# A change to a kernel

A Trainium2 kernel in raw Bass. Each change is traced through the code before it is run; then its result is given, and at the end why.

## The inputs

From the reference program:

~~~python
D_MODEL = 1024
BATCH = 1
SEQ = 1024
DEPTH = 2
GRID_W = 64
CTX_LEN = 256
CONV_W = 3
EPS = 1e-6
SC_CH = 512
FT_CH = 512
FT_GROUPS = 4
FT_GROUP_CH = FT_CH // FT_GROUPS
EVEN_IN = 3 * SC_CH + FT_CH
EVEN_OUT = SC_CH + FT_CH
ATT_HEADS = 8
ATT_KV_HEADS = 2
ATT_GROUP = ATT_HEADS // ATT_KV_HEADS
HEAD_DIM = 64
ATT_SCALE = HEAD_DIM ** -0.5
WINDOW = 128
BLOCK = 128
ROPE_THETA = 10000.0
ML_HEADS = 4
ML_QK_DIM = 64
ML_V_DIM = 128
ML_CHUNK = 64
ATT_Q = ATT_HEADS * HEAD_DIM
ATT_KV = ATT_KV_HEADS * HEAD_DIM
ML_QK = ML_HEADS * ML_QK_DIM
ML_V = ML_HEADS * ML_V_DIM
ODD_IN = ATT_Q + 2 * ATT_KV + 2 * ML_QK + 2 * ML_V + 4 * ML_HEADS
ODD_OUT = ATT_Q + ML_V
D_FF = 2816
N_EVEN = (DEPTH + 1) // 2
N_ODD = DEPTH // 2
kernel_name = "hybrid_conv_fourier_swa_mlstm_dit"
_drawn_inputs = setup_inputs
def setup_inputs(seed: int = 0) -> dict:
    key = jax.random.key(seed)
    ks = jax.random.split(key, 20)
    nrm = lambda k, shape, scale: jax.random.normal(k, shape, jnp.float32) * scale
    return {
        "x": nrm(ks[0], (BATCH, SEQ, D_MODEL), 1.0),
        "c": nrm(ks[1], (BATCH, D_MODEL), 1.0),
        "ctx": nrm(ks[2], (BATCH, CTX_LEN, D_MODEL), 1.0),
        "c_ctx": nrm(ks[3], (D_MODEL,), 1.0),
        "ada_w": nrm(ks[4], (DEPTH, D_MODEL, 6 * D_MODEL), 0.5 * D_MODEL ** -0.5),
        "ada_b": nrm(ks[5], (DEPTH, 6 * D_MODEL), 0.02),
        "norm_g": 1.0 + nrm(ks[6], (DEPTH, 2, D_MODEL), 0.02),
        "even_w_in": nrm(ks[7], (N_EVEN, D_MODEL, EVEN_IN), D_MODEL ** -0.5),
        "even_conv": nrm(ks[8], (N_EVEN, CONV_W, SC_CH), CONV_W ** -0.5),
        "even_w_out": nrm(ks[9], (N_EVEN, EVEN_OUT, D_MODEL), EVEN_OUT ** -0.5),
        "odd_w_in": nrm(ks[10], (N_ODD, D_MODEL, ODD_IN), D_MODEL ** -0.5),
        "odd_gate_b": jnp.array([0.0, 3.0, 0.0, 3.0], jnp.float32)[None, :, None] + nrm(ks[11], (N_ODD, 4, ML_HEADS), 0.1),
        "odd_q_g": 1.0 + nrm(ks[12], (N_ODD, HEAD_DIM), 0.02),
        "odd_k_g": 1.0 + nrm(ks[13], (N_ODD, HEAD_DIM), 0.02),
        "odd_sink": nrm(ks[14], (N_ODD, ATT_HEADS), 0.5),
        "odd_w_out": nrm(ks[15], (N_ODD, ODD_OUT, D_MODEL), ODD_OUT ** -0.5),
        "ffn_w_up": nrm(ks[16], (DEPTH, D_MODEL, 2 * D_FF), D_MODEL ** -0.5),
        "ffn_conv": nrm(ks[17], (DEPTH, CONV_W, D_FF), CONV_W ** -0.5),
        "ffn_w_down": nrm(ks[18], (DEPTH, D_FF, D_MODEL), D_FF ** -0.5),
    }
def setup_inputs(seed=0):
    import zlib
    import numpy as np
    out = dict(_drawn_inputs(seed))
    spreads = {}
    factors = {'odd_q_g': 8.0, 'odd_k_g': 8.0, 'odd_sink': 8.0}
    for name, (base, spread) in spreads.items():
        noise = np.random.default_rng([zlib.crc32(name.encode()), seed]).standard_normal(out[name].shape)
        drawn = base * np.exp(spread * noise) if base else spread * noise
        out[name] = __import__('jax').numpy.asarray(drawn.astype(out[name].dtype))
    for name, factor in factors.items():
        out[name] = (out[name] * factor).astype(out[name].dtype)
    return out
~~~

## The kernel

This version passes the check below. Parts that the changes do not touch are left out, as marked.

~~~python
import math
from contextlib import ExitStack
import numpy as np
import concourse.bass as bass
from concourse import mybir
F32 = mybir.dt.float32
F32R = mybir.dt.float32r
ALU = mybir.AluOpType
ACT = mybir.ActivationFunctionType
AX = mybir.AxisListType
P = 128
DM, KT = 1024, 8
SEQ, CTX = 1024, 256
TOK = SEQ + CTX
NT = TOK // P
BLOCKS = [(0, 512, 0), (512, 512, 0), (1024, 256, 1)]
# ... lines 17 to 21 left out
def program(nc, a):
    es = ExitStack()
    with es:
        def sb(name, shape, dt=F32, stack=None):
            return (stack or es).enter_context(nc.sbuf_tensor(name, shape, dt))
        def sem(name):
            return es.enter_context(nc.semaphore(name))
# ... lines 29 to 37 left out
        gcol = sb("gcol", [P, 30, 8])
# ... lines 39 to 45 left out
        den = sb("den", [P, 2, 4, 2])
# ... lines 47 to 85 left out
        with so:
# ... lines 87 to 93 left out
            with ExitStack() as s2:
# ... lines 95 to 99 left out
                with ExitStack() as s3:
                    kA = sb("kA", [P, TOK], F32, s3)
                    vAt = sb("vAt", [P, 12, P], F32, s3)
                    G = sb("G", [P, TOK], F32, s3)
# ... lines 104 to 111 left out
                with ExitStack() as s3:
                    C = sb("C", [P, 4, 129], F32, s3)
# ... lines 114 to 116 left out
                    XE = sb("XE", [P, 2, 4, P], F32, s3)
                    WT = sb("WT", [P, 2, 4, P], F32, s3)
# ... lines 119 to 137 left out
            with ExitStack() as s2:
                R_rst = sb("R_rst", [P, TOK], F32, s2)
                R_fl = sb("R_fl", [P, TOK], F32, s2)
                R_b = sb("R_b", [P, TOK], F32, s2)
                R_del = sb("R_del", [P, TOK], F32, s2)
                sb("fill6", [P, 4 * TOK], F32, s2)
                R_a = sb("R_a", [P, TOK], F32, s2)
                R_m = sb("R_m", [P, TOK], F32, s2)
                kMt = sb("kMt", [P, NT, 256], F32, s2)
        hsum = qA[:, :, :].rearrange("p a b -> p (a b)").rearrange("p (c v) -> p c v", c=8)
        COS, SIN = rtab[:, 0:1024], rtab[:, 1024:2048]
        ROT, BD = rtab[:, 2048:2176], rtab[:, 2176:2304]
        PS = es.enter_context(nc.psum_tensor("PS", [P, 8, 512], F32))
# ... lines 151 to 245 left out
        def ffn_loads(sp, F):
# ... lines 247 to 249 left out
            def one(j, n, dst, view):
                sp.wait_ge(s_lo, j - 1)
                slot = (F.sp + n) % 2
                sp.dma_start(dst[slot], view).then_inc(s_stage[slot], 16)
            one(F.job, 0, st3, up_view(0))
            st2 = [stage[:, s, :] for s in range(2)]
            with sp.Fori(0, PAIRS) as i:
                j = i * 6 + (F.job + 1)
                one(j, 1, st3, up_view(i * 256 + DFF))
                one(j + 1, 2, st3, up_view(i * 256 + P))
                one(j + 2, 3, st3, up_view(i * 256 + (DFF + P)))
                one(j + 3, 4, st2, down[bass.ds(i * 256, P), :])
# ... lines 262 to 271 stand in the diff
                for q, (wt, ht) in enumerate(((w_hi, h_hi), (w_hi, h_lo), (w_lo, h_hi))):
                    last = nc.tensor.matmul(PS[:, bank, 0:w], wt[:, wslot, k, :], ht[:, k, c0:c0 + w],
                                            start=(k == 0 and q == 0), stop=(k == KT - 1 and q == 2))
            last.then_inc(s_proj, 1)
# ... lines 276 to 327 left out
        def norm_cols(pe, q, n):
            c0, w, _ = BLOCKS[n]
# ... lines 330 to 365 left out
        def fourier_pe(pe, g, stage):
# ... lines 367 to 374 left out
            if stage < 2:
# ... lines 376 to 378 left out
                for j in range(5):
                    c0 = j * P if j < 4 else (516 if stage == 0 else 512)
                    dst = PS[:, 6, j * P:(j + 1) * P] if j < 4 else PS[:, 7, 0:P]
# ... lines 382 to 404 left out
        DOWN_BANK = (6, 7, 2)
        def ffn_pe(pe, F, ada_from=None):
# ... lines 407 to 417 left out
            def down(i, last=False):
# ... lines 419 to 422 left out
                for o in range(KT):
                    for n in range(nb):
                        c = o * nb + n
                        c0, w, _ = F.blocks[n]
# ... lines 427 to 430 left out
                        for f in range(2):
                            for wt, at_ in ((d_hi, a_hi), (d_hi, a_lo), (d_lo, a_hi)):
                                ins = nc.tensor.matmul(PS[:, DOWN_BANK[n], 0:w], wt[:, f, o * P:(o + 1) * P],
                                                       at_[:, f, c0:c0 + w], start=(mm == 0), stop=(mm == 5))
                                mm += 1
                        ins.then_inc(s_down, 1)
# ... lines 437 to 472 left out
            for c in range(KT * nb):
                n, o = divmod(c, KT)
                c0, w, _ = F.blocks[n]
# ... lines 476 to 479 left out
                for f in range(2):
                    for q, (wt, at_) in enumerate(((d_hi, a_hi), (d_hi, a_lo), (d_lo, a_hi))):
                        ins = nc.tensor.matmul(PS[:, c % 3, 0:w], wt[:, f, o * P:(o + 1) * P],
# ... lines 483 to 494 left out
        def hi_job(act, j, dst, used=None, slot=None, count=None):
# ... lines 496 to 506 left out
        def sq_act(act, q, k, n):
            c0, w, _ = BLOCKS[n]
# ... lines 509 to 568 left out
        def ffn_act(act, F, ada_from=None):
# ... lines 570 to 582 left out
            def gate(i, half, after=None):
                if not (isinstance(i, int) and i * 2 + F.fc0 + half == 0):
                    act.wait_ge(s_fc, i * 2 + (F.fc0 + half))
                for n in range(nb):
                    c0, w, _ = F.blocks[n]
# ... lines 588 to 598 left out
            def a_half(i, half):
                if half == 0 and not isinstance(i, int):
                    act.wait_ge(s_down, i * (KT * nb) + F.down)
                for n in range(nb):
                    c0, w, _ = F.blocks[n]
# ... lines 604 to 646 left out
        def chain(dve, ins):
            vn[0] += 1
            ins.then_inc(s_v, 1)
            dve.wait_ge(s_v, vn[0])
        def lo_job(dve, j, wslot):
            dve.wait_ge(s_hi, j + 1)
            nc.vector.tensor_tensor(w_lo[:, wslot, :, :], st3[j % 2], w_hi[:, wslot, :, :].bitcast(F32),
                                    ALU.subtract).then_inc(s_lo, 1)
        def ada_write(dve, j, slot=None, m=None):
            slot = j % 2 if slot is None else slot
            dve.wait_ge(s_asel, j + 1)
            if isinstance(j, int):
                dst, b = mod[:, j, :], cols[:, j:j + 1]
            else:
                dst, b = mod[:, bass.ds(j, 1), :], cols[:, bass.ds(j, 1)]
# ... lines 662 to 672 left out
        def sum_vec(dve, q, k, n):
            c0, w, _ = BLOCKS[n]
# ... lines 675 to 715 left out
        def fold(dve, u, e, o, half, last=False):
            nc.vector.tensor_copy(e[:, 0:half + 1:half], u[:, 0:half + 1:half])
            nc.vector.tensor_tensor(e[:, 1:half], u[:, 1:half], u[:, 2 * half - 1:half:-1], ALU.add)
            ins = nc.vector.tensor_tensor(o[:, 1:half], u[:, 1:half], u[:, 2 * half - 1:half:-1], ALU.subtract)
# ... lines 720 to 727 left out
        def fourier_vec(dve, g, last):
            y = Y[:, 4 + g, :]
            if not last:
# ... lines 731 to 733 left out
                nc.vector.tensor_tensor(y[:, 1023:512:-1], PS[:, 6, 1:512], QS[:, 1:512], ALU.add).then_inc(s_fy, 1)
# ... lines 735 to 738 left out
            nc.vector.tensor_tensor(y[:, 1279:1152:-1], PS[:, 6, 1:P], QS[:, 513:640], ALU.add).then_inc(s_fy, 1)
# ... lines 740 to 747 left out
        def add_residual(dve, bank, o, c0, w, gate_):
            nc.vector.scalar_tensor_tensor(X[:, o, c0:c0 + w], PS[:, bank, 0:w], gate_, X[:, o, c0:c0 + w],
                                           ALU.mult, ALU.add).then_inc(s_res, 1)
        def ffn_vec(dve, F, ada_from=None):
# ... lines 752 to 763 left out
            def conv(i, half):
# ... lines 765 to 768 left out
                for t_ in range(3):
                    tap = cols[:, bass.ds(f + (taps + FT * t_), 1)]
                    src = fpad[:, t_:t_ + F.cw]
                    if t_ == 0:
                        ins = nc.vector.tensor_scalar(fcv[:, 0:F.cw], src, tap, None, ALU.mult)
                    else:
                        ins = nc.vector.scalar_tensor_tensor(fcv[:, 0:F.cw], src, tap, fcv[:, 0:F.cw], ALU.mult, ALU.add)
                    if t_ < 2:
                        ins.then_inc(s_v, 1)
                        dve.wait_ge(s_v, i * 4 + (F.v0 + 2 * half + t_ + 1))
                    else:
                        ins.then_inc(s_fc, 1)
            def product(i, half):
                dve.wait_ge(s_fs, i * 2 + (F.fc0 + half + 1))
                for n in range(nb):
                    c0, w, _ = F.blocks[n]
# ... lines 785 to 789 left out
                    nc.vector.tensor_tensor(fcv[:, s0:s0 + w], fcv[:, s0:s0 + w], PS[:, 3 + n, 0:w],
                                            ALU.mult).then_inc(s_fp, 1)
            def product_lo(i, half):
                for n in range(nb):
                    c0, w, _ = F.blocks[n]
# ... lines 795 to 859 left out
        NODD = len(odd_tiles)
        J_ODD = J_FFN0 + 6 * PAIRS + 1
        odd_job = [J_ODD + n if n < 2 else J_ODD + n - 1 for n in range(NODD)]
        odd_job[2] = None
        J_OUT1 = J_ODD + NODD - 1
# ... lines 865 to 871 left out
        LAT = BLOCKS[:2]
# ... lines 873 to 908 left out
        s_O = sem("attention_out_ready")
        s_yA = sem("attention_hi")
        s_yV = sem("attention_lo")
        s_att = sem("attention_chain")
# ... lines 913 to 919 stand in the diff
        s_gt = sem("gate_rows_transposed")
        s_gc = sem("gate_columns_copied")
        s_mA = sem("mlstm_scores_ready")
        s_mB = sem("mlstm_exponents_made")
        s_mC = sem("mlstm_exponentiated")
        s_mD = sem("mlstm_weights_made")
        s_mE = sem("mlstm_out_ready")
        s_wv = sem("mlstm_values_weighted")
        s_mF = sem("mlstm_out_read")
        s_fT = sem("mlstm_out_transposed")
        s_fm = sem("mlstm_gated")
        s_fhi = sem("mlstm_mix_hi")
        s_flo = sem("mlstm_mix_lo")
# ... lines 933 to 939 left out
        def achain(act, ins):
            an[0] += 1
            ins.then_inc(s_act, 1)
# ... lines 943 to 947 left out
        def layer1_loads(sp):
# ... lines 949 to 970 left out
            sp.wait_ge(s_yV, 8)
            sp.dma_start(sel[:, :, :], a["row_select"]).then_inc(s_rst, 16)
            sp.dma_start(mm_mask[:, :, :], a["mlstm_masks"]).then_inc(s_rst, 16)
            for o in range(KT):
                if o == 2:
                    sp.wait_ge(s_flo, 8)
# ... lines 977 to 990 left out
        def layer1_pool(gp):
            for n, (dst, src) in enumerate((
# ... lines 993 to 995 left out
                gp.dma_start(dst, src).then_inc(s_small, 16)
# ... lines 997 to 1008 left out
            for u, (src, c0, _, _) in enumerate(rope_units):
                if u >= 2:
                    gp.wait_ge(s_rd, u - 1)
                gp.tensor_tensor(rt[u % 2][:, :], src, COS[:, c0:c0 + 512], ALU.mult).then_inc(s_rc, 1)
# ... lines 1013 to 1021 left out
            def block_copies(b, first):
# ... lines 1023 to 1032 left out
                if not first:
                    gp.wait_ge(s_ex, b * 16)
                gp.tensor_copy(rq_s[:, :, :], rq[:, 0:2, bass.ds(b * 8, 8)]).then_inc(s_slr, 1)
                if not first:
                    gp.wait_ge(s_O, b * 4)
                gp.tensor_copy(v_s[:, 0:3, :], vAt[:, bass.ds(b, 3), :]).then_inc(s_slv, 1)
            block_copies(0, True)
            with gp.Fori(1, 8) as b:
                block_copies(b, False)
# ... lines 1042 to 1047 stand in the diff
            for n in range(2, NODD):
                if odd_job[n] is None:
                    pe.wait_ge(s_gll, 1)
                else:
                    pe.wait_ge(s_lo, odd_job[n] + 1)
                for b in range(odd_nb[n]):
                    pe.wait_ge(s_pevA, PEV_ODD + odd_cum[n - 2] + min(b + 1, odd_nb[n - 2]))
                    block_mm(pe, BLOCKS[b], 3 * (n % 2) + b, (n + 1) % 2)
                if pend is not None:
# ... lines 1057 to 1068 left out
                pend = (n, V_TILES.index(n)) if n in V_TILES else None
            rope_pe(pe)
            att_pe(pe, 0, True)
            with pe.Fori(1, 8) as i:
                att_pe(pe, i, False)
            mlstm_pe(pe)
            for o in range(KT):
# ... lines 1076 to 1089 stand in the diff
            ffn_pe(pe, F1)
            for t in range(8):
                for half in range(2):
                    g = 2 * t + half
# ... lines 1094 to 1102 left out
        V_TILES = [n for n, (k, _) in enumerate(odd_tiles) if k in ("va", "vm")]
# ... lines 1104 to 1120 left out
        def rope_pe(pe):
# ... lines 1122 to 1124 left out
            for u, (src, c0, _, t) in enumerate(rope_units):
# ... lines 1126 to 1131 left out
                nc.tensor.matmul(PS[:, u % 2, :], ROT if t is None else rotg[:, :], src, start=True, stop=True).then_inc(s_ro, 1)
# ... lines 1133 to 1139 left out
        def att_pe(pe, i, first):
# ... lines 1141 to 1153 left out
            def outputs(g):
# ... lines 1155 to 1157 left out
                if g == 0:
                    pe.wait_ge(s_slv, i + 1)
                    if not first:
                        pe.wait_ge(s_yV, i)
# ... lines 1162 to 1168 left out
            for u in range(8):
# ... lines 1170 to 1172 left out
                if not (first and u < 2):
                    pe.wait_ge(s_pcA, i * 8 + (u - 1))
                if not (first and u < 1):
                    pe.wait_ge(s_pcV, i * 8 + u)
                for t in range(5):
                    dst = PS[:, 4 + u % 2, t * P:(t + 1) * P] if t < 4 else PS[:, 6, (u % 2) * P:(u % 2 + 1) * P]
                    last = nc.tensor.transpose(dst, pr[:, u % 3, t * P:(t + 1) * P], ident[:, :])
# ... lines 1180 to 1182 left out
            outputs(3)
        m_units = []
        for st_ in range(10):
            m_units.append((0, 8 + st_ if st_ < 2 else st_ - 2, st_ >= 2))
# ... lines 1187 to 1192 stand in the diff
            pe.wait_ge(s_yV, 8)
            for g in range(5):
                if g >= 3:
                    pe.wait_ge(s_gc, g - 2)
# ... lines 1197 to 1201 left out
            srcs = [R_a, R_fl, R_del]
# ... lines 1203 to 1214 left out
            pe.wait_ge(s_zr, 2)
# ... lines 1216 to 1225 left out
            for what, n in order:
                if what == "F":
                    c, at_ = finals[n]
                    pe.wait_ge(s_mF, at_ + 1)
                    if n:
                        pe.wait_ge(s_fm, n)
# ... lines 1232 to 1235 left out
                d, c, _ = m_units[n]
                o = m_out.index(n) if n in m_out else None
                if what == "A":
                    if o:
                        pe.wait_ge(s_mD, 2 * o)
# ... lines 1241 to 1248 left out
                    for h in range(4):
                        last = nc.tensor.matmul(PS[:, 2, h * P:(h + 1) * P], sel[:, 4 * d + h, :], R_b[:, cs], start=True, stop=True)
                    last.then_inc(s_mA, 1)
                else:
# ... lines 1253 to 1258 stand in the diff
                        pe.wait_ge(s_mF, n - 1)
                        for h in range(4):
                            r0 = 64 * (h % 2)
                            dst = PS[:, nb0 + h % 2, (h // 2) * 129:(h // 2 + 1) * 129]
                            nc.tensor.matmul(dst, WT[:, d, h, :], vMt[:, c, h, :], start=True, stop=False)
                            nc.tensor.matmul(dst, qt[r0:r0 + 64, d, h // 2, :], C[r0:r0 + 64, 2 * d + h // 2, :], start=False, stop=True)
                    for h in range(4):
                        r0 = 64 * (h % 2)
                        last = nc.tensor.matmul(PS[r0:r0 + 64, nb0 + h // 2, 258:387], kMt[:, c, h * 64:h * 64 + 64],
# ... lines 1268 to 1270 left out
            pe.wait_ge(s_mF, MF_END)
            pe.wait_ge(s_fm, 7)
            for h in range(4):
                last = nc.tensor.transpose(PS[:, 7, h * P:(h + 1) * P], hsum[:, c, h * P:(h + 1) * P], ident[:, :])
            last.then_inc(s_fT, 1)
        def layer1_act(act):
# ... lines 1277 to 1279 left out
            for n, (kind, t) in enumerate(odd_tiles):
                if 1 <= n and n + 1 < NODD:
                    used = PR_ODD + (5 if n == 1 else odd_cum[n])
                    if odd_job[n + 1] is None:
                        act.wait_ge(s_gw, 8 * 16)
                        act.wait_ge(s_proj, used)
                        nc.scalar.activation(w_hi[:, n % 2, :, :], gw[:, :, :], ACT.Copy).then_inc(s_ghl, 1)
# ... lines 1287 to 1290 left out
                for b in range(odd_nb[n]):
                    c0, w, _ = BLOCKS[b]
                    if b == 0 and n in (4, 6, 8):
# ... lines 1294 to 1296 left out
                        nc.scalar.activation(kt[:, 0:w_], PS[:, 7, 0:w_], ACT.Sqrt, bias=eps_t[:, 0:1], scale=1.0 / 64).then_inc(s_kr, 1)
# ... lines 1298 to 1311 left out
                    if n in V_TILES and V_TILES.index(n) and b == 0:
                        act.wait_ge(s_vt, 3 * V_TILES.index(n))
                    act.wait_ge(s_proj, PR_ODD + (2 * b + n + 1 if n < 2 else odd_cum[n] + b + 1))
                    src = PS[:, 3 * (n % 2) + b, 0:w]
                    if kind == "g":
                        ins = nc.scalar.activation(G[:, c0:c0 + w], src, ACT.Identity, bias=gate_b[:, 0:1])
                    elif kind == "om":
                        ins = nc.scalar.activation(oM[:, t, c0:c0 + w], src, ACT.Sigmoid)
                    elif kind == "km":
                        ins = nc.scalar.activation(kM[:, t, c0:c0 + w], src, ACT.Copy, scale=0.125)
                    else:
                        dst = {"ka": kA[:, c0:c0 + w], "qa": qA[:, t, c0:c0 + w] if b < 2 else None, "va": vtmp[:, c0:c0 + w],
                               "vm": vtmp[:, c0:c0 + w], "qm": qM[:, t % 2, c0:c0 + w] if b < 2 else None}[kind]
                        ins = nc.scalar.activation(dst, src, ACT.Copy)
                    ins.then_inc(s_pevA, 1)
            act.wait_ge(s_proj, PR_OUT1)
            act.wait_ge(s_pevA, PEV_ODD + odd_cum[-1])
            for u, (src, _, _, t) in enumerate(rope_units[2:]):
# ... lines 1330 to 1333 left out
            nc.scalar.activation(rq[:, 2, :], PS[:, 2, 0:64], ACT.Sqrt, bias=eps_t[:, 0:1], scale=1.0 / 64).then_inc(s_rr, 1)
            att_act(act, 0, True)
            act.wait_ge(s_rd, 10)
            achain(act, nc.scalar.activation(lnr[64:128, :], G[64:128, :], ACT.Abs))
            achain(act, nc.scalar.activation(lnr[64:128, :], lnr[64:128, :], ACT.Exp, scale=-1.0))
            nc.scalar.activation(lnr[64:128, :], lnr[64:128, :], ACT.Ln, bias=ones[64:128, 0:1]).then_inc(s_g1, 1)
            with act.Fori(1, 8) as i:
# ... lines 1341 to 1350 stand in the diff
                    sq_act(act, 3, o, n)
            root_act(act, 3, 0)
            root_act(act, 3, 1)
            h_act(act, 3, 0, {3: lambda: hi_job(act, F1.job + 1, w_hi[:, 1 - F1.ws, :, :], PR_FFN1)})
            h_act(act, 3, 1)
            ffn_act(act, F1)
            for g in range(0, 16, 2):
                act.wait_ge(s_oT, g + 1)
                nc.scalar.activation(out_tm[:, g // 2, 0:512], PS[:, g % 6, :], ACT.Copy).then_inc(s_ocA, 1)
        def out_hi(act, o):
            j = J_OUT1 + o
            act.wait_ge(s_wo[j % 2], 32 * (sum(1 for x in range(o + 1) if (J_OUT1 + x) % 2 == j % 2)))
            hi_job(act, j, w_hi[:, o % 2, :, :], PR_OUT1 - odd_nb[-1] if o == 0 else PR_OUT1 + 2 * (o - 1))
        def att_act(act, i, first):
# ... lines 1365 to 1373 left out
            for u in range(8):
                act.wait_ge(s_pt, i * 8 + (u + 1))
                g = u // 2
                if not (first and g < 2):
                    act.wait_ge(s_O, i * 4 + (g - 1))
                nc.scalar.activation(pT[:, g % 2, 0:4, (u % 2) * P:(u % 2 + 1) * P],
                                     PS[:, 4 + u % 2, :].rearrange("p (t q) -> p t q", t=4), ACT.Copy).then_inc(s_pcA, 1)
                if u + 2 < 8:
                    exps(u + 2)
        def att_hi(act, i):
            act.wait_ge(s_O, i * 4)
            nc.scalar.activation(h_hi[:, 0:4, bass.ds(i * P - P, P)], PS[:, 7, :].rearrange("p (j q) -> p j q", j=4),
                                 ACT.Copy).then_inc(s_yA, 1)
        def mlstm_act(act):
            act.wait_ge(s_yV, 8)
            for g in range(5):
                act.wait_ge(s_gt, g + 1)
                for q in range(4):
# ... lines 1392 to 1401 stand in the diff
                if g < 4:
                    cnt = 8 if g < 3 else 6
                    src = PS[:, g % 2, 0:cnt * 64].rearrange("p (s d r) -> p s d r", s=cnt, d=2)[:, :, :, 0:4]
                    nc.scalar.activation(gcol[:, 8 * g:8 * g + cnt, :].rearrange("p s (d r) -> p s d r", d=2), src,
                                         ACT.Copy).then_inc(s_gc, 1)
                else:
                    nc.scalar.activation(dec_bc[:, :, :], PS[:, 2, 0:40].rearrange("p (d c) -> p d c", d=4), ACT.Copy).then_inc(s_gc, 1)
            act.wait_ge(s_gc, 10)
            def values(n):
                d, c, _ = m_units[n]
                if n >= 2:
                    act.wait_ge(s_mE, n - 1)
                for h in range(4):
                    nc.scalar.activation(wv[:, d, h, :], vMt[:, c, h, :], ACT.Copy,
                                         scale=gcol[:, 10 + c, 4 * d + h:4 * d + h + 1]).then_inc(s_wv, 1)
            act.wait_ge(s_ones, 5)
            def final_hi(i):
                c = finals[i][0]
                act.wait_ge(s_fm, i + 1)
                nc.scalar.activation(h_hi[:, 4:8, c * P:(c + 1) * P], gated(c), ACT.Copy).then_inc(s_fhi, 1)
            for n in range(len(m_units) + 1):
                for i, (_, at_) in enumerate(finals):
                    if at_ + 3 == n:
                        final_hi(i)
                if n < len(m_units):
                    d, c, out = m_units[n]
                    values(n)
                    if out:
# ... lines 1430 to 1435 stand in the diff
        def gated(c):
            return hsum[:, c, :].rearrange("p (h t) -> p h t", h=4)
        def layer1_vec(dve):
            for n in range(3):
# ... lines 1440 to 1445 left out
            for n in range(1, NODD):
                if n + 1 < NODD and odd_job[n + 1] is None:
# ... lines 1448 to 1452 left out
                if n in (4, 6, 8):
# ... lines 1454 to 1457 left out
                    nc.vector.scalar_tensor_tensor(kA[:, k0:k0 + w_], kA[:, k0:k0 + w_], head_g[:, 1:2], kt[:, 0:w_],
                                                   ALU.mult, ALU.mult).then_inc(s_kn, 1)
                if n - 1 in V_TILES:
                    q = V_TILES.index(n - 1)
                    for g, (t0, cnt) in enumerate(V_GROUPS):
                        dve.wait_ge(s_vt, 3 * q + g + 1)
                        src = PS[:, 6 + (3 * q + g) % 2, 0:cnt * P].rearrange("p (t c) -> p t c", t=cnt)
                        if q == 0:
                            r0 = (1, 5, 10)[g]
                            dst = vAt[:, r0:r0 + cnt, :]
                        else:
                            dst = vMt[:, t0:t0 + cnt, q - 1, 0:P]
                        nc.vector.tensor_copy(dst, src).then_inc(s_vc, 1)
# ... lines 1471 to 1475 left out
            nc.vector.tensor_scalar(rotg[:, :], ROT, head_g[:, 0:1], None, ALU.mult).then_inc(s_rg, 1)
            chain(dve, nc.vector.tensor_scalar(nsink[:, :], sink[:, :], -1.0, None, ALU.mult))
            for u, (_, c0, dst, t) in enumerate(rope_units):
# ... lines 1479 to 1483 left out
                if t is None:
                    nc.vector.tensor_tensor(dst, rt[u % 2][:, :], rt[2][:, :], ALU.add).then_inc(s_rd, 1)
                else:
                    dve.wait_ge(s_rq, u - 1)
                    nc.vector.scalar_tensor_tensor(dst, rt[u % 2][:, :], head_g[:, 0:1], rt[2][:, :], ALU.mult, ALU.add).then_inc(s_rd, 1)
            dve.wait_ge(s_rr, 1)
            chain(dve, nc.vector.reciprocal(rq[:, 1, :], rq[:, 2, :]))
            nc.vector.tensor_scalar(rq[:, 0, :], rq[:, 1, :], 0.125, None, ALU.mult).then_inc(s_ri, 1)
            dve.wait_ge(s_ri, 1)
            nc.vector.tensor_scalar(rq[:, 1, :], rq[:, 0, :], -1.0, None, ALU.mult).then_inc(s_ri, 1)
            dve.wait_ge(s_amk, 16)
            att_vec(dve, 0, 0, True)
            with dve.Fori(1, 7) as i:
                att_vec(dve, i, 1, False)
            att_vec(dve, 7, 2, False)
# ... lines 1499 to 1508 stand in the diff
                    if o == 0 and n == 0:
                        dve.wait_ge(s_back, 32)
                    dve.wait_ge(s_proj, PR_OUT1 + 2 * o + n + 1)
# ... lines 1512 to 1517 left out
            h_vec(dve, 3, 0, {6: lambda: lo_job(dve, F1.job + 1, 1 - F1.ws)})
# ... lines 1519 to 1523 left out
        def att_vec(dve, i, var, first):
            def top(u):
# ... lines 1526 to 1534 left out
                nc.vector.tensor_tensor_reduce(out=pr[:, u % 3, :].rearrange("p (c k) -> p c k", c=2),
                                               in0=PS[:, 2 * (u % 2):2 * (u % 2) + 2, 0:320],
                                               in1=amask[:, var, :].rearrange("p (c k) -> p c k", c=2),
                                               scale=1.0, scalar=-3.0e38, op0=ALU.add, op1=ALU.max,
                                               accum_out=st8[:, u, 0:1]).then_inc(s_att, 1)
                dve.wait_ge(s_att, i * 24 + att_n(u, 0))
                nc.vector.tensor_scalar(st8[:, u, 1:2], st8[:, u, 0:1], rq_s[:, 1, u:u + 1], nsink[:, u:u + 1],
                                        ALU.mult, ALU.min).then_inc(s_nm, 1)
# ... lines 1543 to 1548 left out
            for u in range(8):
                dve.wait_ge(s_ex, i * 16 + (2 * u + 2))
                nc.vector.tensor_tensor(st8[:, u, 4:5], st8[:, u, 3:4], st8[:, u, 2:3], ALU.add).then_inc(s_att, 1)
                dve.wait_ge(s_att, i * 24 + att_n(u, 1))
                nc.vector.reciprocal(st8[:, u, 5:6], st8[:, u, 4:5]).then_inc(s_att, 1)
                dve.wait_ge(s_att, i * 24 + att_n(u, 2))
                nc.vector.tensor_scalar(pr[:, u % 3, :], pr[:, u % 3, :], st8[:, u, 5:6], None, ALU.mult).then_inc(s_pn, 1)
# ... lines 1556 to 1562 left out
        def att_lo(dve, i):
            dve.wait_ge(s_yA, i)
            nc.vector.tensor_tensor(h_lo[:, 0:4, bass.ds(i * P - P, P)], PS[:, 7, :].rearrange("p (j q) -> p j q", j=4),
                                    h_hi[:, 0:4, bass.ds(i * P - P, P)].bitcast(F32), ALU.subtract).then_inc(s_yV, 1)
        def mlstm_vec(dve):
            v = nc.vector
            fw, bw, rows_ = slice(0, 32), slice(32, 64), slice(0, 64)
# ... lines 1570 to 1572 left out
            chain(dve, v.scalar_tensor_tensor(R_fl[0:64, :], G[64:128, :], 0.0, lnr[64:128, :], ALU.min, ALU.subtract))
            chain(dve, v.tensor_tensor_scan(R_b[fw, :], lnr[fw, :], R_fl[fw, :], 0.0, ALU.mult, ALU.add))
            chain(dve, v.tensor_tensor_scan(R_b[bw, ::-1], lnr[bw, ::-1], R_fl[bw, ::-1], 0.0, ALU.mult, ALU.add))
            chain(dve, v.memset(R_del[0:64, :], 0.0))
            for dst, src in ((R_del[fw, 128:1024:128], R_b[fw, 127:1023:128]), (R_del[fw, 1152:1153], R_b[fw, 1151:1152]),
                             (R_del[fw, 0:1], R_b[fw, 1279:1280]), (R_del[bw, 127:1023:128], R_b[bw, 128:1024:128]),
                             (R_del[bw, 1023:1024], R_b[bw, 1024:1025]), (R_del[bw, 1151:1152], R_b[bw, 1152:1153])):
                chain(dve, v.tensor_copy(dst, src))
            chain(dve, v.tensor_tensor(R_a[rows_, :], G[rows_, :], R_b[rows_, :], ALU.subtract))
# ... lines 1582 to 1588 stand in the diff
                              (m_rows[fw, 0, 9:10], R_m[fw, 1151:1152], R_b[fw, 1151:1152]),
                              (m_rows[bw, 0, 0:7], R_m[bw, 128:1024:128], R_b[bw, 128:1024:128]),
                              (m_rows[bw, 0, 7:9], R_m[bw, 1024:1153:128], R_b[bw, 1024:1153:128])):
                chain(dve, v.tensor_tensor(dst, x, y, ALU.add))
            chain(dve, v.tensor_copy(m_rows[fw, 1, :], R_m[fw, 127:1280:128]))
            chain(dve, v.tensor_copy(m_rows[bw, 1, :], R_m[bw, 0:1280:128]))
            ch = lambda t: t[0:64, :].rearrange("p (c t) -> p c t", t=P)
# ... lines 1596 to 1605 stand in the diff
                dve.wait_ge(s_fT, i + 1)
                v.tensor_tensor(gated(c), PS[:, 7, :].rearrange("p (h t) -> p h t", h=4), oM[:, :, c * P:(c + 1) * P],
                                ALU.mult).then_inc(s_fm, 1)
            for n in range(len(m_units) + 1):
                if n < len(m_units) and m_units[n][2]:
                    d, c, _ = m_units[n]
                    o = m_out.index(n)
                    dve.wait_ge(s_mA, o + 1)
                    if o >= 2:
                        dve.wait_ge(s_mE, n - 1)
                        dve.wait_ge(s_mD, 2 * o - 2)
                    for h in range(4):
                        v.scalar_tensor_tensor(XE[:, d, h, :], PS[:, 2, h * P:(h + 1) * P], gcol[:, c, 4 * d + h:4 * d + h + 1],
                                               mm_mask[:, d, :], ALU.add, ALU.add).then_inc(s_mB, 1)
# ... lines 1620 to 1628 stand in the diff
                    if at_ + 2 == n:
                        gate(i)
            gate(7)
            for i, (c, _) in enumerate(finals):
                dve.wait_ge(s_fhi, i + 1)
                v.tensor_tensor(h_lo[:, 4:8, c * P:(c + 1) * P], gated(c), h_hi[:, 4:8, c * P:(c + 1) * P].bitcast(F32),
                                ALU.subtract).then_inc(s_flo, 1)
        def mlstm_read(dve, n):
            v = nc.vector
            d, c, out = m_units[n]
# ... lines 1639 to 1658 stand in the diff
                    ins = v.tensor_copy(C[:, 2 * d + p2, :], src)
                else:
                    ins = v.scalar_tensor_tensor(C[:, 2 * d + p2, :], C[:, 2 * d + p2, :], dec_bc[:, 2 * d + p2, c:c + 1], src, ALU.mult, ALU.add)
            ins.then_inc(s_mF, 1)
        @block.sync
        def _(sp):
            fc = a["ffn_conv"].rearrange("l w (m p) -> (l w m) p", p=P)
            for dst, src in (
# ... lines 1667 to 1673 left out
            ):
                sp.dma_start(dst, src).then_inc(s_rows, 16)
# ... lines 1676 to 1698 left out
        def _(gp):
            done = 0
            def step(ins):
                nonlocal done
                done += 1
                ins.then_inc(s_const, 1)
# ... lines 1705 to 1725 left out
        def _(pe):
# ... lines 1727 to 1753 left out
            for j in range(2, NEV):
# ... lines 1755 to 1757 left out
                for n in range(3):
# ... lines 1759 to 1766 left out
                    block_mm(pe, BLOCKS[n], 3 * (j % 2) + n, j % 2,
                             hook=(lambda: fourier_pe(pe, j - 2, n)) if j <= 5 else None)
# ... lines 1769 to 1774 left out
            for o in range(KT):
                pe.wait_ge(s_lo, J_OUT0 + o + 1)
                for n in range(3):
# ... lines 1778 to 1782 left out
                    block_mm(pe, BLOCKS[n], 3 * (o % 2) + n, o % 2, KT * n if o == 0 else None, ready_sem=s_mlo)
# ... lines 1784 to 1796 left out
        def _(act):
            act.wait_ge(s_rowT, 1)
            nc.scalar.activation(cols[:, :], PS[:, 7, 0:288], ACT.Copy).then_inc(s_cols, 1)
# ... lines 1800 to 1803 left out
            for g in range(0, 2 * NT, 2):
                act.wait_ge(s_xT, g + 1)
                nc.scalar.activation(X[:, 0:4, (g // 2) * P:(g // 2 + 1) * P],
                                     PS[:, g % 6, :].rearrange("p (k t) -> p k t", k=4), ACT.Copy).then_inc(s_xcA, 1)
            for g in range(6):
# ... lines 1809 to 1812 left out
                if g in (1, 2, 3, 5):
                    m = min(g - 1, 3)
                    act.wait_ge(s_amm, 4 * m + 4)
                    nc.scalar.activation(ada4[:, m, :], PS[:, 3 + m, :], ACT.Copy).then_inc(s_aev, 4)
# ... lines 1817 to 1822 left out
            for j in range(NEV):
# ... lines 1824 to 1831 left out
                for n, (c0, w, _) in enumerate(BLOCKS):
                    bank = 3 * (j % 2) + n
                    if j < 4:
# ... lines 1835 to 1840 left out
                        nc.scalar.activation(U[:, c0:c0 + w], PS[:, bank, 0:w], ACT.Copy).then_inc(s_pevA, 1)
                    elif (j - 4) % 3 == 0:
# ... lines 1843 to 1846 left out
                        nc.scalar.activation(gpad[:, g0:g0 + w], PS[:, bank, 0:w], ACT.Copy).then_inc(s_pevA, 1)
# ... lines 1848 to 1869 left out
        def _(dve):
# ... lines 1871 to 1898 left out
            for j in range(NEV):
# ... lines 1900 to 1912 left out
                for n, (c0, w, _) in enumerate(BLOCKS):
                    bank = 3 * (j % 2) + n
# ... lines 1915 to 2024 left out
~~~

## The check

Each version is built for the chip and then run in the instruction-level simulator with its race detector on. The run must end, and the outputs must be finite and agree with the reference within bounds. A version can fail by a data race, a semaphore race, a deadlock, NaN or inf, wrong values, a read of memory that it has not written, or a refusal by the build. The simulator fills memory that was never written with NaN and refuses most reads of bytes that still belong to an earlier tile. The race detector takes semaphore waits and drains, with what follows from them, as order. Queue order serves between TensorE's matmuls and transposes, except in the row-tile case below; on another engine it does not order a compute instruction's write after an earlier compute instruction's read, whatever the distance. It also counts as data races, when nothing orders them, two engines on one PSUM bank and 32-partition quadrant, reads included; two matmuls from different row tiles of one tiling mode into one bank and quadrant; and two Pool instructions in which different Q7 cores both read or both write the same 16 partitions, the cores being counted from each operand's start partition. A wait on an engine's compute instruction covers its earlier compute instructions. Most reads of SBUF or PSUM bytes last written under another tensor's name are refused, padding included.

## Change 1, to the kernel above

~~~diff
--- before.py
+++ after.py
@@ -262,10 +262,10 @@
                 one(j + 4, 5, st2, down[bass.ds(i * 256 + P, P), :])
                 one(j + 5, 6, st3, up_view(i * 256 + 256))
         CONST = 10
-        def block_mm(pe, blk, bank, wslot, ready=None, hook=None, ready_sem=None):
+        def block_mm(pe, blk, bank, wslot, ready=None, hook=None, ready_sem=None, hook_at=6):
             c0, w, _ = blk
             for k in range(KT):
-                if k == 6 and hook is not None:
+                if k == hook_at and hook is not None:
                     hook()
                 if ready is not None:
                     pe.wait_ge(ready_sem or s_hlo, ready + k + 1)
@@ -913,7 +913,11 @@
         s_tick = sem("attention_scores_waited_for")
         s_rst = sem("row_tables_loaded")
         s_lnr = sem("scan_resets_loaded")
-        s_zr = sem("spare_rows_zeroed")
+        s_zr = sem("rows_zeroed")
+        s_mx = sem("running_maximum_done")
+        s_gxp = sem("minus_m_made")
+        s_mr = sem("mlstm_inverse_ready")
+        s_hs = sem("mlstm_first_sums")
         s_g1 = sem("log_gate_part")
         s_gexp = sem("gate_rows_exponentiated")
         s_gx = sem("gate_exponents_made")
@@ -1042,6 +1046,9 @@
             gp.wait_ge(s_yV, 8)
             gp.memset(R_rst[64:128, :], 0.0).then_inc(s_zr, 1)
             gp.memset(R_b[64:128, :], 0.0).then_inc(s_zr, 1)
+            gp.wait_ge(s_mx, 1)
+            gp.wait_ge(s_zr, 2)
+            gp.tensor_tensor(R_del[0:64, :], R_b[0:64, :], R_m[0:64, :], ALU.add).then_inc(s_gxp, 1)
         def layer1_pe(pe):
             first_pair(pe, 2, ((s_lo, J_ODD + 1), (s_lo, J_ODD + 2)), (1, 0), ((s_res, RES_FFN0), (s_fp, 6 * PAIRS)))
             pend = (1, 0)
@@ -1076,14 +1083,11 @@
                 pe.wait_ge(s_lo, J_OUT1 + o + 1)
                 for n in range(2):
                     if o < 2:
-                        pe.wait_ge(s_fm, 8)
                         pe.wait_ge(s_mF, MF_END)
                     else:
                         pe.wait_ge(s_res, RES_FFN0 + 2 * (o - 2) + n + 1)
-                    if o == 0 and n == 0:
-                        pe.wait_ge(s_yV, 8)
-                        pe.wait_ge(s_flo, 8)
-                    block_mm(pe, LAT[n], 3 * (o % 2) + n, o % 2)
+                    block_mm(pe, LAT[n], 3 * (o % 2) + n, o % 2, hook_at=4,
+                             hook=(lambda: pe.wait_ge(s_flo, 8)) if o == n == 0 else None)
             norm_cols(pe, 3, 0)
             norm_bcast(pe, 3, 0)
             norm_cols(pe, 3, 1)
@@ -1187,6 +1191,7 @@
             m_units.append((1, 9 - st_, st_ >= 2))
         m_out = [n for n, u in enumerate(m_units) if u[2]]
         MF_END = len(m_units)
+        m_first = [n for n in m_out if n < max(x for x in m_out if m_units[x][1] == m_units[n][1])]
         finals = sorted(((c, max(n for n, u in enumerate(m_units) if u[2] and u[1] == c)) for c in range(8)),
                         key=lambda f: f[1])
         def mlstm_pe(pe):
@@ -1253,6 +1258,8 @@
                     nb0 = 3 + 2 * d
                     if n >= 2:
                         pe.wait_ge(s_mF, n - 1)
+                        if n - 2 in m_first:
+                            pe.wait_ge(s_hs, m_first.index(n - 2) + 1)
                     pe.wait_ge(s_wv, 4 * (n + 1))
                     if o is not None:
                         pe.wait_ge(s_mD, 2 * o + 2)
@@ -1341,10 +1348,10 @@
                 att_act(act, i, False)
             att_hi(act, 8)
             mlstm_act(act)
-            out_hi(act, 0)
             for o in range(KT):
                 if o + 1 < KT:
-                    out_hi(act, o + 1)
+                    if o:
+                        out_hi(act, o + 1)
                 else:
                     hi_job(act, F1.job, w_hi[:, F1.ws, :, :], PR_OUT1 + 14)
                 for n in range(2):
@@ -1392,10 +1399,12 @@
                     t, c = divmod(4 * g + q, 10)
                     ins = nc.scalar.activation(kMt[:, c, t * P:(t + 1) * P], PS[:, 3 + g % 3, q * P:(q + 1) * P], ACT.Copy)
                 ins.then_inc(s_gc, 1)
+            out_hi(act, 0)
+            out_hi(act, 1)
             for n, (t, sc) in enumerate(((R_rst, 1.0), (R_fl, 1.0), (R_del, -1.0))):
-                act.wait_ge(s_gx, n + 1)
+                act.wait_ge(*((s_gx, n + 1) if n < 2 else (s_gxp, 1)))
                 nc.scalar.activation(t[0:64, :], t[0:64, :], ACT.Exp, scale=sc).then_inc(s_gexp, 1)
-            act.wait_ge(s_gx, 4)
+            act.wait_ge(s_gx, 3)
             nc.scalar.activation(m_rows[:, 2, :], m_rows[:, 2, :], ACT.Exp).then_inc(s_gexp, 1)
             for g in range(5):
                 act.wait_ge(s_gt, g + 6)
@@ -1430,6 +1439,15 @@
                         o = m_out.index(n)
                         act.wait_ge(s_mB, 4 * (o + 1))
                         nc.scalar.activation(XE[:, d, :, :], XE[:, d, :, :], ACT.Exp).then_inc(s_mC, 1)
+                if n - 1 in m_first:
+                    d, c, _ = m_units[n - 1]
+                    act.wait_ge(s_mr, m_out.index(n - 1) + 1)
+                    act.wait_ge(s_mF, n)
+                    for h in range(4):
+                        ins = nc.scalar.activation(hsum[:, c, h * P:(h + 1) * P],
+                                                   PS[:, 3 + 2 * d + h % 2, (h // 2) * 129:(h // 2) * 129 + P],
+                                                   ACT.Copy, scale=den[:, d, h, 1:2])
+                    ins.then_inc(s_hs, 1)
             for i, (_, at_) in enumerate(finals):
                 if at_ + 3 > len(m_units):
                     final_hi(i)
@@ -1499,10 +1517,9 @@
             att_lo(dve, 8)
             mlstm_vec(dve)
             for o in range(KT):
-                if o == 0:
-                    lo_job(dve, J_OUT1, 0)
                 if o + 1 < KT:
-                    lo_job(dve, J_OUT1 + o + 1, (o + 1) % 2)
+                    if o:
+                        lo_job(dve, J_OUT1 + o + 1, (o + 1) % 2)
                 else:
                     lo_job(dve, F1.job, F1.ws)
                 for n, (c0, w, v) in enumerate(LAT):
@@ -1582,7 +1599,9 @@
             chain(dve, v.tensor_tensor_scan(R_m[fw, 1024:1280], R_del[fw, 1024:1280], R_a[fw, 1024:1280], 0.0, ALU.add, ALU.max))
             chain(dve, v.tensor_tensor_scan(R_m[fw, 0:1024], R_del[fw, 0:1024], R_a[fw, 0:1024], R_m[fw, 1279:1280], ALU.add, ALU.max))
             chain(dve, v.tensor_tensor_scan(R_m[bw, 1279:1023:-1], R_del[bw, 1279:1023:-1], R_a[bw, 1279:1023:-1], 0.0, ALU.add, ALU.max))
-            chain(dve, v.tensor_tensor_scan(R_m[bw, 1023::-1], R_del[bw, 1023::-1], R_a[bw, 1023::-1], R_m[bw, 1024:1025], ALU.add, ALU.max))
+            v.tensor_tensor_scan(R_m[bw, 1023::-1], R_del[bw, 1023::-1], R_a[bw, 1023::-1], R_m[bw, 1024:1025],
+                                 ALU.add, ALU.max).then_inc(s_mx, 1)
+            dve.wait_ge(s_mx, 1)
             chain(dve, v.memset(m_rows[:, :, :], 0.0))
             for dst, x, y in ((m_rows[fw, 0, 1:8], R_m[fw, 127:1023:128], R_b[fw, 127:1023:128]),
                               (m_rows[fw, 0, 0:1], R_m[fw, 1279:1280], R_b[fw, 1279:1280]),
@@ -1596,10 +1615,12 @@
             bc = lambda n: m_rows[:, n, :].rearrange("p (c o) -> p c o", o=1).broadcast_to((64, 10, P))
             v.tensor_tensor(ch(R_rst), bc(0), ch(R_m), ALU.subtract).then_inc(s_gx, 1)
             v.tensor_tensor(ch(R_fl), ch(R_a), bc(1), ALU.subtract).then_inc(s_gx, 1)
-            v.tensor_tensor(R_del[0:64, :], R_b[0:64, :], R_m[0:64, :], ALU.add).then_inc(s_gx, 1)
             v.tensor_tensor(m_rows[:, 2, :], m_rows[:, 0, :], m_rows[:, 1, :], ALU.subtract).then_inc(s_gx, 1)
-            dve.wait_ge(s_gx, 4)
+            dve.wait_ge(s_gx, 3)
+            dve.wait_ge(s_gxp, 1)
             chain(dve, v.tensor_scalar(R_b[0:64, :], R_m[0:64, :], -1.0, None, ALU.mult))
+            lo_job(dve, J_OUT1, 0)
+            lo_job(dve, J_OUT1 + 1, 1)
             dve.wait_ge(s_gc, 10)
             def gate(i):
                 c = finals[i][0]
@@ -1620,9 +1641,9 @@
                     v.tensor_tensor(qt[:, d, :, :], qM[:, :, c * P:(c + 1) * P],
                                     PS[:, 0, 256:512].rearrange("p (a b) -> p a b", a=2), ALU.mult)
                     dve.wait_ge(s_mC, o + 1)
-                    for e in range(2):
-                        v.tensor_tensor(WT[:, d, e::2, :], XE[:, d, e::2, :],
-                                        PS[:, e, 0:256].rearrange("p (a b) -> p a b", a=2), ALU.mult).then_inc(s_mD, 1)
+                    v.tensor_tensor(WT[:, d, :, :].rearrange("p (a e) t -> p e a t", e=2),
+                                    XE[:, d, :, :].rearrange("p (a e) t -> p e a t", e=2),
+                                    PS[:, 0:2, 0:256].rearrange("p e (a b) -> p e a b", a=2), ALU.mult).then_inc(s_mD, 2)
                 if n >= 1:
                     mlstm_read(dve, n - 1)
                 for i, (_, at_) in enumerate(finals):
@@ -1639,20 +1660,22 @@
             nb0 = 3 + 2 * d
             dve.wait_ge(s_mE, n + 1)
             if out:
-                for e in range(2):
-                    dn = PS[:, nb0 + e, 128:258:129]
-                    chain(dve, v.tensor_tensor(den[:, d, e::2, 0], dn, gcol[:, 20 + c, 4 * d + e:4 * d + 4:2], ALU.max))
-                    chain(dve, v.scalar_tensor_tensor(den[:, d, e::2, 0], dn, -1.0, den[:, d, e::2, 0], ALU.mult, ALU.max))
-                chain(dve, v.reciprocal(den[:, d, :, 1], den[:, d, :, 0]))
-                first = (c < 4) == (d == 0)
-                for h in range(4):
-                    src = PS[:, nb0 + h % 2, (h // 2) * 129:(h // 2) * 129 + P]
-                    dst = hsum[:, c, h * P:(h + 1) * P]
-                    if first:
-                        ins = v.tensor_scalar(dst, src, den[:, d, h, 1:2], None, ALU.mult)
-                    else:
-                        ins = v.scalar_tensor_tensor(dst, src, den[:, d, h, 1:2], dst, ALU.mult, ALU.add)
-                chain(dve, ins)
+                dn = PS[:, nb0:nb0 + 2, 128:258:129]
+                dst = den[:, d, :, 0].rearrange("p (a e) -> p e a", e=2)
+                gm = gcol[:, 20 + c, 4 * d:4 * d + 4].rearrange("p (a e) -> p e a", e=2)
+                if n - 2 in m_first:
+                    dve.wait_ge(s_hs, m_first.index(n - 2) + 1)
+                chain(dve, v.tensor_tensor(dst, dn, gm, ALU.max))
+                chain(dve, v.scalar_tensor_tensor(dst, dn, -1.0, dst, ALU.mult, ALU.max))
+                v.reciprocal(den[:, d, :, 1], den[:, d, :, 0]).then_inc(s_mr, 1)
+                if n not in m_first:
+                    dve.wait_ge(s_mr, m_out.index(n) + 1)
+                    other = next(x for x in m_first if m_units[x][1] == c)
+                    dve.wait_ge(s_hs, m_first.index(other) + 1)
+                    for h in range(4):
+                        dst = hsum[:, c, h * P:(h + 1) * P]
+                        v.scalar_tensor_tensor(dst, PS[:, nb0 + h % 2, (h // 2) * 129:(h // 2) * 129 + P], den[:, d, h, 1:2],
+                                               dst, ALU.mult, ALU.add)
             for p2 in range(2):
                 src = PS[:, nb0 + p2, 258:387]
                 if n < 2:
~~~

### Trace

1. The hunks, in order.
- `block_mm` gains `hook_at`, default 6.
- New semaphores `s_mx`, `s_gxp`, `s_mr`, `s_hs`.
- Pool gains `R_del = R_b + R_m` on partitions 0:64.
- Output projection: `s_fm`, `s_yV` waits dropped; `s_flo` wait moved to k = 4 of block o = n = 0; banks 0, 1, 3, 4.
- `m_first` defined.
- TensorE unit n waits `s_hs` when n − 2 is in `m_first`.
- `out_hi(act, 0)`, `out_hi(act, 1)` move into `mlstm_act`; `w_hi` slots 0, 1.
- ScalarE waits on `s_gx` renumbered; `R_del` waits `s_gxp`.
- ScalarE writes first sums into `hsum` from banks 3..6, scale `den`.
- `lo_job` for J_OUT1, J_OUT1 + 1 moves into `mlstm_vec`.
- Last `R_m` scan increments `s_mx`.
- VectorE loses the `R_del` add, waits `s_gx` 3 and `s_gxp` 1.
- `WT` product merged, `s_mD` += 2.
- `mlstm_read`: `den` ops merged, reciprocal increments `s_mr`, last `chain` removed.

2. Unit tables. n = 2·st + d. For d = 0, c = st − 2, so n = 2c + 4; for d = 1, c = 9 − st, so n = 19 − 2c. `m_out` = 4..19, o = n − 4, MF_END = 20. Pairs: c0 (4, 19), c1 (6, 17), c2 (8, 15), c3 (10, 13), c4 (12, 11), c5 (14, 9), c6 (16, 7), c7 (18, 5). `m_first` = 4..11, index n − 4. This matches the old `(c < 4) == (d == 0)`. `finals` has at_ = 12..19.

3. Pool add. Is it ordered? The reads of `R_del` by the scans and the writes of `R_m`, `R_b` on VectorE come before or at the `s_mx` scan; `gp.wait_ge(s_mx, 1)` covers them. The two memsets write partitions 64:128; `gp.wait_ge(s_zr, 2)` orders both before the add. All three operands start at partition 0, in SBUF, legal for GpSimd. VectorE's overwrite of `R_b[0:64]` stands behind `dve.wait_ge(s_gxp, 1)`, and ScalarE's Exp on `R_del` behind `s_gxp` too. The `s_gx` count is now R_rst 1, R_fl 2, m_rows 3; the waits 1, 2, 3 agree.

4. Moved `out_hi` and `lo_job`. `out_hi(0)` needs `s_proj` ≥ PR_OUT1 − odd_nb[-1], `out_hi(1)` needs PR_OUT1 + 0. ScalarE has already passed `act.wait_ge(s_proj, PR_OUT1)`, so both slots are free. The loads for o = 0, 1 are not behind `sp.wait_ge(s_flo, 8)`, which stands at o == 2; the rest of that loop and the body of `hi_job` are left out. The `lo_job`s wait `s_hi`, given by ScalarE before it waits `s_gx`; VectorE makes all three `s_gx` increments before the `lo_job`s. No cycle shows in the printed lines.

5. First sums against TensorE. ScalarE trip n = 5 handles unit 4: waits `s_mr` ≥ 1 and `s_mF` ≥ 5, reads banks 3, 4, raises `s_hs` to 1. `s_mF` ≥ 5 puts VectorE's reads of those banks, the C update included, before ScalarE's, so no two-engine overlap there. TensorE unit 6 reuses banks 3, 4 and waits `s_hs` ≥ 1. Last: unit 11, trip 12, `s_mr` ≥ 8, `s_mF` ≥ 12, `s_hs` = 8, awaited by TensorE unit 13. `mlstm_read(6)` overwrites `den[:, 0]` after `s_hs` ≥ 1. Deadlock? Trip n needs `mlstm_read(n − 1)`, which sits after `s_mC` ≥ o + 1, given earlier in the same ScalarE trip. The chain runs forward. The banks and `den` are guarded for these units.

6. Merged patterns. `dn` is [p, e, a] with columns 128, 257 of bank nb0 + e, head h = 2a + e; `"p (a e) -> p e a"` gives the same head. `WT`, `XE` follow the same split with three free dims and one PSUM input. `s_mD` jumps by 2; waits are 2o, 2o + 2, 2o − 2, all even. The values match the old code.

7. Removed `chain(dve, ins)` and unchained reciprocal. The old wait covered every earlier VectorE instruction of the unit. What relied on it?
- Reciprocal into `den[:, d, :, 1]` at unit n against VectorE's reads in unit n − 2: two chains precede it and cover them.
- `dst` = `den[..., 0]` written at unit n against the reciprocal's read at n − 2: chains of unit n − 1 cover it.
- Non-first sums read `den[..., 1]` after `s_mr` ≥ o + 1 (unit 12: 9, the ninth reciprocal) and `hsum` after `s_hs` (unit 12: other 11, 8).
- C update of unit n against unit n − 2: `s_mE` ≥ n + 1 follows TensorE's `s_mF` ≥ n − 1.
- TensorE's transposes wait `s_mF` ≥ at_ + 1, which covers the unchained sums. `gate(i)` follows through `s_fT`.

8. ScalarE writes into `hsum`, which aliases `qA` under the same name. Earlier readers are the rope and attention phases; `act.wait_ge(s_yV, 8)` opens `mlstm_act`, and that count follows the last attention output, which follows those readers. ScalarE writes each c once before any `gated(c)` use.

9. Output projection, dropped waits. Block o = 0, n = 0 writes `PS[:, 0]` from k = 0 after `s_lo` and `s_mF` ≥ 20 only. Last readers of banks 0, 1 are the `qt` and `WT` products of unit 19, in VectorE trip 19; `mlstm_read(19)` raises `s_mF` to 20 in trip 20, so they are covered. ScalarE's `gcol` copies from banks 0, 1 precede `dve.wait_ge(s_gc, 10)`. `h_hi[:, 0:4]`, `h_lo[:, 0:4]` for k = 0..3: `mlstm_pe` opens with `pe.wait_ge(s_yV, 8)`, kept. For k ≥ 4 the hook waits `s_flo` ≥ 8, after `s_fhi`, after `s_fm` 8, before the k = 4 matmuls. `gate(7)` reads bank 7, not bank 0, so overlap with k = 0..3 is harmless. Banks 1, 3, 4 are written after the hook. ScalarE's last read of banks 3, 4 is unit 10, behind `s_hs` ≥ 7 at TensorE unit 12. A wait inside the accumulation group adds no matmul to bank 0.

10. Does the hook deadlock? `s_flo` comes from `mlstm_vec`, whose last need from TensorE is the final transpose, issued before. After it, the loop's o = 0 skips `lo_job`; o = 1 does job J_OUT1 + 2 into slot 0, after `s_hi`, whose `out_hi(2)` waits `s_proj` ≥ PR_OUT1 + 2. That frees `w_lo` slot 0 as well. `s_hi`, `s_lo` increments keep job order.

11. `WT[:, d]` rewrite at unit n waits `s_mE` ≥ n − 1 for o ≥ 2, unchanged. `XE` rewrite waits `s_mD` ≥ 2o − 2, reached by the merged product of o − 2.

12. Weighing. No printed line shows a fault. The riskiest new access is ScalarE's read of banks 3..6 between VectorE's reads and TensorE's next write, closed by `act.wait_ge(s_mF, n)` and `pe.wait_ge(s_hs, m_first.index(n - 2) + 1)`. Residual risk lies in the left-out load and `hi_job` lines, a race first, a hang second. The forecast is a pass.

Verdict before the run: it passes the check (chance of passing: 77 in 100).

### Result

The version passed the check.

## Why change 1 passed

A near version failed with a data race:

~~~text
PsumBankConflict: PSUM bank conflict (core 0): Activation READ(PS) and the earlier DVE READ(PS) both use PSUM bank 3, partitions 0-31, and nothing orders them: the earlier instruction is DVE instruction #1670 and engine Activation is only synchronized with DVE instructions through #1669.
[cut]
~~~

From that version to this one:

~~~diff
--- before.py
+++ after.py
@@ -1443,4 +1443,5 @@
                     d, c, _ = m_units[n - 1]
                     act.wait_ge(s_mr, m_out.index(n - 1) + 1)
+                    act.wait_ge(s_mF, n)
                     for h in range(4):
                         ins = nc.scalar.activation(hsum[:, c, h * P:(h + 1) * P],
~~~

The change moves the first sums into `hsum` from VectorE to ScalarE, so ScalarE now reads PSUM banks `3 + 2 * d + h % 2`. In `mlstm_read` VectorE raises `s_mr` at the reciprocal, but afterwards still reads `PS[:, nb0 + p2, 258:387]` for the `C` update, and only then raises `s_mF`. With `s_mr` alone, ScalarE's copy of columns 0:128 of bank 3 for unit 4 (d = 0, nb0 = 3) is unordered against VectorE's read of columns 258:387 of that bank.

The columns are disjoint and both accesses are reads. The Trainium skill, page "PSUM — Partial Sum Buffer", states that two engines on one bank and 32-partition quadrant collide even then, and the check counts it as a race.

`act.wait_ge(s_mF, n)` closes it: trip n = 5 waits for `s_mF` ≥ 5, raised by the last `C` update of unit 4, which covers the earlier one. The near version lacks this line. Its message has ScalarE synchronized through #1669, likely the reciprocal, and names #1670 on bank 3, likely the `p2` = 0 update directly after it. Before the change only VectorE read these banks inside the loop over `m_units`; ScalarE's `kMt` copies from `PS[:, 3 + g % 3, ...]` come before that loop. On the other side, `pe.wait_ge(s_hs, m_first.index(n - 2) + 1)` holds back TensorE's next write; no run of a version without it is shown.

The trace in hindsight. The forecast was right. Step 5 decided it: it placed VectorE's reads of banks 3, 4, "the C update included", before ScalarE's through `s_mF` ≥ 5, the line whose absence gave the near version's conflict. The unit tables of step 2 and the counts of steps 5 and 7 recount correctly.

Step 4 and the end of step 10 rested on the left-out load loop and `hi_job` body; step 8 rested on left-out attention lines for the order of the `qA` readers; step 7's C check assumed a left-out `s_mE` increment. The pass settles step 12's residual race and hang doubts for the simulator, not for the chip.

To carry over. When a PSUM read moves from VectorE to ScalarE, check that ScalarE waits on VectorE's last access to that bank and quadrant, not only on the instruction that makes its scale operand; disjoint columns and read against read do not excuse the pair.
